# A change to a kernel

A Trainium2 kernel in Tile. Each change is traced through the code before it is run; then its result is given, and at the end why.

## The inputs

From the reference program:

~~~python
D_MODEL = 1024
BATCH = 1
SEQ = 256
DEPTH = 2
N_A = DEPTH // 2
N_B = DEPTH - N_A
N_HEADS = 8
HEAD_DIM = D_MODEL // (2 * N_HEADS)
V_DIM = 2 * HEAD_DIM
CONV_WIDTH = 3
N_GROUPS = 4
EXPERTS_PER_GROUP = 4
N_EXPERTS = N_GROUPS * EXPERTS_PER_GROUP
TOP_K = 2
D_EXPERT = D_MODEL // 2
Q_BLOCK = 128
EPS = 1e-6
NEG_INF = -1e30
kernel_name = "yoco_shortconv_diffattn_hmoe_adaln"
_drawn_inputs = setup_inputs
def setup_inputs(seed: int = 0) -> dict:
    key = jax.random.key(seed)
    ks = iter(jax.random.split(key, 40))
    D = D_MODEL
    f32 = jnp.float32
    def nrm(shape, s):
        return jax.random.normal(next(ks), shape, f32) * s
    return {
        "x": nrm((BATCH, SEQ, D), 1.0),
        "c": nrm((BATCH, D), 1.0),
        "mod_w": nrm((DEPTH, D, 6 * D), 0.5 * D ** -0.5),
        "mod_b": nrm((DEPTH, 6 * D), 0.02),
        "norm_mix_g": 1.0 + nrm((DEPTH, D), 0.02),
        "norm_ffn_g": 1.0 + nrm((DEPTH, D), 0.02),
        "conv_in_w": nrm((N_A, D, 3 * D), D ** -0.5),
        "conv_w": nrm((N_A, CONV_WIDTH, D), CONV_WIDTH ** -0.5),
        "conv_b": nrm((N_A, D), 0.02),
        "conv_out_w": nrm((N_A, D, D), D ** -0.5),
        "kv_mod_w": nrm((D, 2 * D), 0.5 * D ** -0.5),
        "kv_mod_b": nrm((2 * D,), 0.02),
        "kv_norm_g": 1.0 + nrm((D,), 0.02),
        "kv_w": nrm((D, 2 * D), D ** -0.5),
        "q_w": nrm((N_B, D, D), D ** -0.5),
        "lam_q1": nrm((N_B, HEAD_DIM), 0.1),
        "lam_k1": nrm((N_B, HEAD_DIM), 0.1),
        "lam_q2": nrm((N_B, HEAD_DIM), 0.1),
        "lam_k2": nrm((N_B, HEAD_DIM), 0.1),
        "subln_g": 1.0 + nrm((N_B, V_DIM), 0.02),
        "o_w": nrm((N_B, D, D), D ** -0.5),
        "router_group_w": nrm((DEPTH, D, N_GROUPS), D ** -0.5),
        "router_group_b": nrm((DEPTH, N_GROUPS), 0.01),
        "router_exp_w": nrm((DEPTH, D, N_EXPERTS), D ** -0.5),
        "router_exp_b": nrm((DEPTH, N_EXPERTS), 0.01),
        "exp_w1": nrm((DEPTH, N_EXPERTS, D, D_EXPERT), D ** -0.5),
        "exp_w3": nrm((DEPTH, N_EXPERTS, D, D_EXPERT), D ** -0.5),
        "exp_w2": nrm((DEPTH, N_EXPERTS, D_EXPERT, D), D_EXPERT ** -0.5),
        "final_norm_g": 1.0 + nrm((D,), 0.02),
    }
def setup_inputs(seed=0):
    import zlib
    import numpy as np
    out = dict(_drawn_inputs(seed))
    spreads = {}
    factors = {'norm_mix_g': 3.212,
     'norm_ffn_g': 3.769,
     'conv_b': 6.073,
     'kv_mod_b': 5.704,
     'kv_norm_g': 8.0,
     'lam_q1': 4.506,
     'lam_k1': 5.762,
     'lam_q2': 4.751,
     'lam_k2': 8.0,
     'subln_g': 7.807,
     'router_group_b': 6.49,
     'router_exp_b': 7.587,
     'final_norm_g': 2.743}
    for name, (base, spread) in spreads.items():
        noise = np.random.default_rng([zlib.crc32(name.encode()), seed]).standard_normal(out[name].shape)
        drawn = base * np.exp(spread * noise) if base else spread * noise
        out[name] = __import__('jax').numpy.asarray(drawn.astype(out[name].dtype))
    for name, factor in factors.items():
        out[name] = (out[name] * factor).astype(out[name].dtype)
    return out
~~~

## The kernel

This version passes the check below. Parts that the changes do not touch are left out, as marked.

~~~python
import math
from contextlib import ExitStack
import concourse.bass as bass
import concourse.tile as tile
from concourse import mybir
from concourse._compat import with_exitstack
from concourse.masks import make_identity
F32 = mybir.dt.float32
FR = mybir.dt.float32r
BF16 = mybir.dt.bfloat16
I32 = mybir.dt.int32
ALU = mybir.AluOpType
AF = mybir.ActivationFunctionType
AX = mybir.AxisListType
PSUM = bass.MemoryType.PSUM
D = 1024
S = 256
K = 8
NH = 8
NE = 16
CAP = 64
EPS = 1e-6
LAMBDA_INIT = 0.8 - 0.6 * math.exp(-0.3)
NW = 14
NT = 11
LA = 3
OV = 3, 6
TICK = 2
NG = 4
@with_exitstack
def tile_yoco_trunk(ctx: ExitStack, tc: tile.TileContext,
                    x, c, mod_w, mod_b, norm_mix_g, norm_ffn_g, conv_in_w, conv_w, conv_b,
                    conv_out_w, kv_mod_w, kv_mod_b, kv_norm_g, kv_w, q_w, lam_q1, lam_k1,
                    lam_q2, lam_k2, subln_g, o_w, router_group_w, router_group_b,
                    router_exp_w, router_exp_b, exp_w1, exp_w3, exp_w2, final_norm_g, out):
    nc = tc.nc
    PE, V, A, G = nc.tensor, nc.vector, nc.scalar, nc.gpsimd
    const = ctx.enter_context(tc.tile_pool(name="const", bufs=1))
    wp = ctx.enter_context(tc.tile_pool(name="wp", bufs=NW))
    bigp = ctx.enter_context(tc.tile_pool(name="bigp", bufs=5))
    rowp = ctx.enter_context(tc.tile_pool(name="rowp", bufs=2))
    p2k = ctx.enter_context(tc.tile_pool(name="p2k", bufs=NT))
    p1 = ctx.enter_context(tc.tile_pool(name="p1", bufs=1))
    sm = ctx.enter_context(tc.tile_pool(name="sm", bufs=1))
    acc = ctx.enter_context(tc.tile_pool(name="acc", bufs=8, space=PSUM))
    ctx.enter_context(tc.manual_schedule())
    def ps(name):
        return acc.tile([128, 512], F32, name=name, tag="acc")
    def hi_part(hi, a):
        A.activation(hi, a, AF.Copy)
    def lo_part(eng, lo, a, hi):
        eng.tensor_tensor(lo, a, hi.bitcast(F32), op=ALU.subtract)
    def t2k(name, dt=F32, n=512):
        return p2k.tile([128, n], dt, name=name, tag="t2k")
    def pk(w):
        return w.rearrange("(p k) f -> p k f", p=128)
    def kp(w):
        return w.rearrange("(k p) f -> p k f", p=128)
    def half(h):
        return slice(512 * h, 512 * h + 512)
    stream = []
    def add(*ks, n=2):
        for i in range(n):
            for key, src in ks:
                m = src.shape[1] // n
                stream.append((key, i * m, src[:, i * m:i * m + m]))
    def mod_chunk(l, v, h):
        add((("mod", l, v, h), pk(mod_w[l][:, half(2 * v + h)])))
    def pair(l, n, last=False):
        es = (2 * n, 2 * n + 1)
        add(*((("w1", l, e), pk(exp_w1[l, e])) for e in es))
        add(*((("w3", l, e), pk(exp_w3[l, e])) for e in es), n=4 if last else 2)
        if last:
            for h in range(2):
                add(*((("w2", l, e, h), pk(exp_w2[l, e])[:, :, half(h)]) for e in es), n=2 + 2 * h)
        else:
            add(*((("w2", l, e), pk(exp_w2[l, e])) for e in es))
    for v in range(2):
        for h in range(2):
            mod_chunk(0, v, h)
    CIN = [(blk, j) for j in range(2) for blk in "cvb"]
    for i, (blk, j) in enumerate(CIN):
        s0 = 2 * "bcv".index(blk) + j
        add((("cin", blk, j), pk(conv_in_w[0][:, half(s0)])))
        mod_chunk(0, 2 + i // 2, i % 2)
    for h in range(2):
        add((("cout", h), kp(conv_out_w[0][:, half(h)])))
        mod_chunk(0, 5, h)
    for v in range(2):
        for h in range(2):
            add((("kvm", v, h), pk(kv_mod_w[:, half(2 * v + h)])))
    for n in range(8):
        pair(0, n)
    for h in range(4):
        add((("kv", h), pk(kv_w[:, half(h)])))
        if h < 2:
            mod_chunk(1, 0, h)
            if h == 1:
                mod_chunk(1, 1, 0)
        else:
            mod_chunk(1, (1, 2)[h - 2], (1, 0)[h - 2])
    for h, vs in enumerate((((2, 1),), ((3, 0), (3, 1)))):
        add((("q", h), pk(q_w[0][:, half(h)])))
        for v in vs:
            mod_chunk(1, *v)
    add(*((("o", h), kp(o_w[0][:, half(h)])) for h in range(2)))
    mod_chunk(1, 4, 0)
    mod_chunk(1, 4, 1)
    mod_chunk(1, 5, 0)
    mod_chunk(1, 5, 1)
    for n in range(8):
        pair(1, n, n == 7)
    where, size, tiles = {}, {}, {}
    for i, (key, k0, src) in enumerate(stream):
        where[key, k0] = i
        size[key] = src.shape[1]
    nxt = [0]
    part = [None, 2048]
    def upto(n):
        while nxt[0] < min(n, len(stream)):
            key, k0, src = stream[nxt[0]]
            kn, fn = src.shape[1:]
            if kn * fn < 2048:
                if part[1] == 2048:
                    part[:] = [wp.tile([128, 2048], F32, name="w"), 0]
                w = part[0][:, part[1]:part[1] + kn * fn].rearrange("p (n f) -> p n f", n=kn)
                part[1] += kn * fn
            else:
                w = wp.tile([128, kn, fn], F32, name="w")
            nc.sync.dma_start(w, src)
            tiles[key, k0] = w
            nxt[0] += 1
    def W(key, k, n=1):
        k0 = k - k % size[key]
        upto(where[key, k0] + 1)
        w = tiles[key, k0]
        return w[:, k - k0, :] if n == 1 else w[:, k - k0:k - k0 + n, :]
    prepared, order = {}, []
    def prepare(n):
        while len(prepared) < min(n, len(order)):
            kk = order[len(prepared)]
            w = W(*kk)
            hi, lo = t2k("whi", FR), t2k("wlo", FR)
            hi_part(hi, w)
            lo_part(V if kk[1] % 4 == 1 and kk[0] not in (("q", 1), ("o", 0), ("o", 1)) else G, lo, w, hi)
            prepared[kk] = hi, lo
    def parts(key, k):
        prepare(order.index((key, k)) + LA)
        return prepared[key, k]
    class Proj:
        def __init__(self, key, xh, xl, across, name):
            self.key, self.xh, self.xl, self.across = key, xh, xl, across
            self.p = [ps(name), ps(name)]
            if across:
                for p in self.p:
                    PE.matmul(p, lhsT=zero.to_broadcast([128, 128]), rhs=zero.to_broadcast([128, 512]),
                              start=True, stop=False)
        def step(self, k, tts=(0, 1)):
            wh, wl = parts(self.key, k)
            xh, xl = self.xh(k), self.xl(k)
            for i, (w, x) in enumerate(((wh, xh), (wh, xl), (wl, xh))):
                first, last = k + i == 0, k + i == K + 1
                if self.across:
                    for b in range(4):
                        PE.matmul(self.p[b // 2][:, 256 * (b % 2):256 * (b % 2) + 256],
                                  lhsT=w[:, 128 * b:128 * b + 128], rhs=x,
                                  start=False, stop=last and b % 2 == 1)
                else:
                    for tt in tts:
                        PE.matmul(self.p[tt], lhsT=x[:, 128 * tt:128 * tt + 128], rhs=w,
                                  start=first, stop=last)
    xs = const.tile([128, 2, D], F32, name="xs")
    for tt in range(2):
        nc.sync.dma_start(xs[:, tt], x[0, 128 * tt:128 * tt + 128, :])
    R = const.tile([42, 512], F32, name="R")
    rows = (
        (40, c, "o (r f) -> (o r) f"),
        (0, mod_b, "l (r f) -> (l r) f"),
        (24, kv_mod_b, "(r f) -> r f"),
        (28, norm_mix_g, "l (r f) -> (l r) f"),
        (32, norm_ffn_g, "l (r f) -> (l r) f"),
        (36, kv_norm_g, "(r f) -> r f"),
        (38, final_norm_g, "(r f) -> r f"),
    )
    for r, src, pat in rows:
        a = src.rearrange(pat, f=512)
        A.dma_start(R[r:r + a.shape[0], :], a)
    ident = const.tile([128, 128], F32, name="ident")
    make_identity(nc, ident)
    neghalf = const.tile([128, 16], F32, name="neghalf")
    G.memset(neghalf, -0.5)
    sel4 = const.tile([128, 1], F32, name="sel4")
    G.memset(sel4, 0.0)
    for j in range(4):
        G.memset(sel4[32 * j:32 * j + 1], 1.0)
    zero = const.tile([128, 1], BF16, name="zero")
    G.memset(zero, 0.0)
    ones = const.tile([128, 128], F32, name="ones")
    G.memset(ones, 1.0)
    iot = const.tile([128, 128], F32, name="iot")
    G.iota(iot, pattern=[[1, 128]], base=0, channel_multiplier=0,
           allow_small_or_imprecise_dtypes=True)
    tri = const.tile([128, 128], F32, name="tri")
# ... lines 204 to 206 left out
    low4 = const.tile([128, 4, 4], F32, name="low4")
# ... lines 208 to 210 left out
    tmp = bigp.tile([128, 2048], F32, name="tmp", tag="big")
# ... lines 212 to 219 left out
    rb = const.tile([128, 2, 20], F32, name="rb")
# ... lines 221 to 232 left out
    Rc = const.tile([128, K, 21], F32, name="Rc")
    V.tensor_copy(Rc, pcol[:, 0:21 * K].rearrange("p (k v) -> p k v", k=K))
    cact = const.tile([128, K], F32, name="cact")
    A.activation(cact, Rc[:, :, 20], AF.Silu)
    rw = const.tile([128, 2, K, 32], F32, name="rw")
# ... lines 238 to 241 left out
    def gemv_pe(key):
        p = ps("pg")
        for i in range(2):
            for j in range(4):
                PE.matmul(p[32 * j:32 * j + 32], lhsT=cact[:, 4 * i + j:4 * i + j + 1].to_broadcast([128, 32]), rhs=W(key, 4 * i + j),
                          start=i == 0, stop=i == 1)
        g = t2k("gsb")
        A.activation(g, p, AF.Copy)
        return g, sel4
    def gemv_v(key):
        g = t2k("gsb")
        def op(k):
            if k == 0:
                V.tensor_scalar(g, W(key, 0), cact[:, 0:1], None, op0=ALU.mult)
            else:
                V.scalar_tensor_tensor(g, W(key, k), cact[:, k:k + 1], g, op0=ALU.mult, op1=ALU.add)
        def add_bias(r):
            V.scalar_tensor_tensor(g[0:42], R, ident[0:42, r:r + 1], g[0:42], op0=ALU.mult, op1=ALU.add)
        return g, ones[:, 0:1], op, add_bias
    waiting, running, ready = [], [], []
    def step(n):
        for _ in range(n):
            if not running:
                if not waiting:
                    return
                t = waiting.pop(0)
                g, o, op, add_bias = gemv_v(t.next_key())
                ops = [lambda k=k, op=op: op(k) for k in range(K)]
                if isinstance(t, Row):
                    ops.append(lambda r=t.bias(len(t.part)), f=add_bias: f(r))
                running.extend([t, (g, o), ops])
            t, part, ops = running
            ops.pop(0)()
            if not ops:
                t.part.append(part)
                ready.append([t, 0])
                running.clear()
    def finish(age=0):
        while ready and ready[0][1] >= age:
            ready.pop(0)[0].finish()
    def tick(n):
        step(n)
        for t in ready:
            t[1] += 1
        finish(3)
    class Cols:
        def __init__(self, keys):
            self.keys, self.pc = list(keys), None
            self.part = []
        def next_key(self):
            return self.keys[len(self.part)]
        def finish(self):
            if self.pc is None:
                self.pc = sm.tile([128, K], F32, name="pcs", bufs=4)
                self.h = 0
            g, s = self.part[self.h]
            p = ps("pc")
            rng = slice(64 * self.h, 64 * self.h + 64)
            for k in range(K):
                PE.matmul(p[rng, k:k + 1], lhsT=g[:, k::8], rhs=s, start=True, stop=True)
            V.tensor_copy(self.pc[rng], p[rng, 0:K])
            self.h += 1
    class Row:
        def __init__(self, l, v):
            self.l, self.v = l, v
            self.row = rowp.tile([128, D], F32, name="row")
            self.part, self.h = [], 0
        def next_key(self):
            return "mod", self.l, self.v, len(self.part)
        def bias(self, h):
            return 12 * self.l + 2 * self.v + h
        def finish(self):
            g, s = self.part[self.h]
            p = ps("pr")
            if s is sel4:
                row_bias(p, self.bias(self.h), start=True, stop=False)
            PE.matmul(p, lhsT=s.to_broadcast([128, 128]), rhs=g, start=s is not sel4, stop=True)
            A.activation(self.row[:, half(self.h)], p, AF.Copy)
            self.h += 1
    def pe_start(task):
        task.part.append(gemv_pe(task.next_key()))
    def at_once(task):
        pe_start(task)
        task.finish()
    def mod_cols(l, v):
        return Cols([("mod", l, v, h) for h in range(2)])
    def shift_scale(prefix, csh, csc, v, gidx):
        sh = const.tile([128, K], F32, name=prefix + "sh")
        V.tensor_add(sh, csh.pc, Rc[:, :, v])
        gsc = const.tile([128, K], F32, name=prefix + "gs")
        V.scalar_tensor_tensor(gsc, csc.pc, 1.0, Rc[:, :, v + 1], op0=ALU.add, op1=ALU.add)
        V.tensor_mul(gsc, gsc, Rc[:, :, gidx])
        return sh, gsc
    def row_bias(p, r, **kw):
        PE.matmul(p, lhsT=ident[0:42, r:r + 1].to_broadcast([42, 128]), rhs=R, **kw)
    class Norm:
        def __init__(self):
            self.ss = sm.tile([128, 2, 2], F32, name="ss", bufs=2)
        def square(self, tt, h):
            A.activation(t2k("sq"), xs[:, tt, half(h)], AF.Square, accum_out=self.ss[:, tt, h:h + 1])
        def rstd(self):
            ms = sm.tile([128, 2], F32, name="ms", bufs=2)
            V.tensor_add(ms, self.ss[:, :, 0], self.ss[:, :, 1])
            V.tensor_scalar(ms, ms, 1.0 / D, EPS, op0=ALU.mult, op1=ALU.add)
            rstd = sm.tile([128, 2], F32, name="rstd", bufs=2)
            G.tensor_tensor(rstd, ms, neghalf[:, 0:2], op=ALU.pow)
            return rstd
        def apply(self):
            rstd = self.rstd()
            xn = bigp.tile([128, 2, D], F32, name="xn", tag="big")
            V.tensor_scalar(xn[:, 0], xs[:, 0], rstd[:, 0:1], None, op0=ALU.mult)
            A.activation(xn[:, 1], xs[:, 1], AF.Copy, scale=rstd[:, 1:2])
            return xn
    def transposed(xn, k2):
        p = ps("ph")
        for kk in range(2):
            for tt in range(2):
                PE.transpose(p[:, 256 * kk + 128 * tt:256 * kk + 128 * tt + 128],
                             xn[:, tt, 2 * k2 + kk::8], ident)
        return p
    def pairs(p):
        return p.rearrange("p (k t) -> p k t", k=2)
    def modulate(h, mod, k, on_v, src=None):
        sh, gsc = mod
        src = h if src is None else src
        if on_v:
            V.tensor_scalar(h, src, gsc[:, k:k + 1], sh[:, k:k + 1], op0=ALU.mult, op1=ALU.add)
        else:
            A.activation(h, src, AF.Identity, scale=gsc[:, k:k + 1], bias=sh[:, k:k + 1])
    def split(xh, xl, x, eng):
        hi_part(xh, x)
        lo_part(eng, xl, x, xh)
    def route(l, hT, fill):
# ... lines 375 to 379 left out
        lq = p2k.tile([128, S], F32, name="lq", tag="t2k")
# ... lines 381 to 385 left out
        lg = sm.tile([128, 2, 20], F32, name="lg")
# ... lines 387 to 392 left out
        ahead = p1.tile(b4, F32, name="ahead", tag="ohc", bufs=4)
        tie = p1.tile(b4, F32, name="tie", tag="ohc", bufs=4)
# ... lines 395 to 398 left out
        rank = sm.tile([128, 2, 20], F32, name="rank")
        V.tensor_reduce(rank.rearrange("p t (g e) -> p (t g) e", e=4), ahead, axis=AX.X, op=ALU.add)
        ohg = sm.tile([128, 2, 4], F32, name="ohg")
        V.tensor_scalar(ohg, rank[:, :, 0:4], 1.0, None, op0=ALU.is_lt)
        sel = sm.tile([128, 3, NE], F32, name="sel")
# ... lines 404 to 413 left out
        m5 = sm.tile([128, 10, 1], F32, name="m5")
        V.tensor_reduce(m5, r4, axis=AX.X, op=ALU.max)
        ex = sm.tile([128, 2, 20], F32, name="ex")
# ... lines 417 to 421 left out
        posm = sm.tile([128, 2, NE], F32, name="posm")
# ... lines 423 to 426 left out
        def weights():
            V.scalar_tensor_tensor(ex[:, :, 4:20], rank[:, :, 4:20], 2.0, ex[:, :, 4:20],
                                   op0=ALU.is_lt, op1=ALU.mult)
            den = sm.tile([128, 2, 5], F32, name="den")
# ... lines 431 to 434 left out
            comb = sm.tile([128, 2, NE], F32, name="comb")
# ... lines 436 to 441 left out
    def most(tot):
        pp = ps("pp")
        PE.matmul(pp[:, 0:16], lhsT=ones, rhs=tot, start=True, stop=True)
        cnt = sm.tile([128, 1], F32, name="cnt")
        V.tensor_reduce(cnt, pp[:, 0:16], axis=AX.X, op=ALU.max)
        cnti = sm.tile([128, 1], I32, name="cnti")
        V.tensor_copy(cnti, cnt)
        return cnti
    class Gather:
        def __init__(self, m, xhl, posm, comb, mod):
            self.m, self.xhl, self.comb, self.mod = m, xhl, comb, mod
            self.oh = p1.tile([128, 2, 4, CAP], FR, name="ohe")
            for tt in range(2):
                V.tensor_tensor(self.oh[:, tt], iot[:, None, 0:CAP].to_broadcast([128, 4, CAP]),
                                posm[:, tt, 4 * m:4 * m + 4][:, :, None].to_broadcast([128, 4, CAP]),
                                op=ALU.is_equal)
            self.xg = bigp.tile([128, K, 4 * CAP], F32, name="xg", tag="big")
# ... lines 459 to 472 left out
        def back(self):
            oh = self.oh.bitcast(F32)
            self.st = p2k.tile([128, 2, S], FR, name="sct", tag="t2k")
            self.cs = sm.tile([128, 2], F32, name="cs", bufs=2)
            p, pc = ps("psc"), ps("pcs")
            for i in range(2):
                o = [oh[:, tt, 2 * i:2 * i + 2].rearrange("p e s -> p (e s)") for tt in range(2)]
                for tt in range(2):
                    PE.transpose(p[:, 256 * i + 128 * tt:256 * i + 128 * tt + 128], o[tt], ident)
                e = 4 * self.m + 2 * i
                for tt in range(2):
                    PE.matmul(pc[:, 2 * i:2 * i + 2], lhsT=o[tt], rhs=self.comb[0][:, tt, e:e + 2],
                              start=tt == 0, stop=tt == 1)
            A.activation(self.st, p.rearrange("p (i t) -> p i t", i=2), AF.Copy)
            for i in range(2):
                r = slice(64 * i, 64 * i + 64)
                A.activation(self.cs[r], pc[r, i:4:2], AF.Copy)
    def moe_up(l, n, xg, nm, mid=None):
        es = (2 * n, 2 * n + 1)
        p = ps("p" + nm)
        for k in range(K):
            for i in range(2):
                c = 64 * (2 * (n % 2) + i)
                PE.matmul(p[64 * i:64 * i + 64], lhsT=xg[:, k, c:c + 64],
                          rhs=W((nm, l, es[i]), k), start=k == 0, stop=k == K - 1)
            if k == 3 and mid is not None:
                mid()
        return p
    def moe_hid(pw1, pw3):
        s = t2k("silu")
        A.activation(s, pw1, AF.Silu)
        V.tensor_mul(s, s, pw3)
        return s
    def moe_hid_T(hid):
        p = ps("pht")
        for k in range(4):
            PE.transpose(p[:, 128 * k:128 * k + 128], hid[:, k::4], ident)
        hT = p2k.tile([128, 4, 128], F32, name="hidT", tag="t2k")
        A.activation(hT, p.rearrange("p (k s) -> p k s", k=4), AF.Copy)
        return hT
    def moe_down(l, n, hT, cs, row, st):
        es = (2 * n, 2 * n + 1)
        ys = []
        py = [ps("py") for _ in range(2)]
        last = l == 1 and n == 7
        for h, k in [(h, k) for h in range(2) for k in range(4)]:
            for i in range(2):
                w = W(("w2", l, es[i], h), k) if last else W(("w2", l, es[i]), k)[:, half(h)]
                PE.matmul(py[h][64 * i:64 * i + 64], lhsT=hT[:, k, 64 * i:64 * i + 64],
                          rhs=w, start=k == 0, stop=k == 3)
            if last and (h, k) == (1, 1):
                moe_scatter(ys, st, then1, (0,))
            if k == 3:
                y = t2k("y")
                V.scalar_tensor_tensor(y, py[h], cs[:, n % 2:n % 2 + 1], row[:, half(h)],
                                       op0=ALU.mult, op1=ALU.mult)
                if n == 7:
                    ys.append((y,))
                else:
                    ys.append((t2k("yh", FR), t2k("yl", FR)))
                    split(*ys[h], y, G)
        return ys, st
    def moe_scatter(ys, st, then=None, hs=(0, 1)):
        for h in hs:
            for tt in range(2):
                p = ps("psx")
                sel = st[:, 128 * tt:128 * tt + 128]
                if len(ys[h]) == 1:
                    PE.matmul(p, lhsT=sel.bitcast(F32), rhs=ys[h][0], start=True, stop=True)
                else:
                    for i, v in enumerate(ys[h]):
                        PE.matmul(p, lhsT=sel, rhs=v, start=i == 0, stop=i == 1)
                V.tensor_add(xs[:, tt, half(h)], xs[:, tt, half(h)], p)
                if then is not None:
                    then(tt, h)
    def moe_overflow(l, xhl, posm, comb, cnti, sh, gsc, row):
        v = nc.values_load(cnti[0:1, 0:1], min_val=0, max_val=S)
        with tc.If(v > CAP):
            with tc.For_i(0, NE, 1) as ei:
                pc = sm.tile([128, 2, 1], F32, name="ovp")
                cc = sm.tile([128, 2, 1], F32, name="ovc")
                V.tensor_copy(pc, posm[:, :, bass.ds(ei, 1)])
                V.tensor_copy(cc, comb[:, :, bass.ds(ei, 1)])
                pb = sm.tile([128, 2, 1], F32, name="ovb")
                oh = p1.tile([128, 2, 128], FR, name="ovo", tag="ohe")
                sc = p1.tile([128, 2, 128], F32, name="ovs", tag="ohc", bufs=4)
                xg = bigp.tile([128, K, 128], F32, name="ovx", tag="big")
                st = p2k.tile([128, S], F32, name="ovst", tag="t2k")
                wt = wp.tile([128, 2 * D], F32, name="w")
                wt2 = wp.tile([128, D], F32, name="w")
                shd = p2k.tile([128, 2, 128], F32, name="ovsl", tag="t2k")
                s, hd = shd[:, 0], shd[:, 1]
                y = t2k("ovy0"), t2k("ovy1")
                for b in range(2):
                    lo = CAP + 128 * b
                    V.tensor_scalar(pb, pc, float(-lo), None, op0=ALU.add)
                    for tt in range(2):
                        V.tensor_scalar(oh[:, tt], iot[:, 0:128], pb[:, tt], None, op0=ALU.is_equal)
                        V.tensor_scalar(sc[:, tt], oh[:, tt].bitcast(F32), cc[:, tt], None, op0=ALU.mult)
                    for k4 in range(2):
                        p = ps("ovg")
                        for kk in range(4):
                            for i, a in enumerate(xhl):
                                for tt in range(2):
                                    PE.matmul(p[:, 128 * kk:128 * kk + 128],
                                              lhsT=a[:, tt, 4 * k4 + kk::8], rhs=oh[:, tt],
                                              start=i + tt == 0, stop=i + tt == 2)
                        for kk in range(4):
                            k = 4 * k4 + kk
                            V.tensor_scalar(xg[:, k], p[:, 128 * kk:128 * kk + 128],
                                            gsc[:, k:k + 1], sh[:, k:k + 1],
                                            op0=ALU.mult, op1=ALU.add)
                    p = ps("ovt")
                    for tt in range(2):
                        PE.transpose(p[:, 128 * tt:128 * tt + 128], sc[:, tt], ident)
                    V.tensor_copy(st, p[:, 0:S])
                    py = [ps("ovy"), ps("ovy")]
                    for fb in range(4):
                        fs = slice(128 * fb, 128 * fb + 128)
                        w1 = wt[:, 0:D].rearrange("p (k f) -> p k f", k=K)
                        w3 = wt[:, D:2 * D].rearrange("p (k f) -> p k f", k=K)
                        w2 = wt2
                        nc.sync.dma_start(w1, exp_w1[l, bass.ds(ei, 1), :, fs].rearrange(
                            "e (p k) f -> p (e k) f", p=128))
                        nc.sync.dma_start(w3, exp_w3[l, bass.ds(ei, 1), :, fs].rearrange(
                            "e (p k) f -> p (e k) f", p=128))
                        nc.sync.dma_start(w2, exp_w2[l, bass.ds(ei, 1), fs, :].rearrange(
                            "e p f -> p (e f)"))
                        p = ps("ovh")
                        for j, w in enumerate((w1, w3)):
                            for k in range(K):
                                PE.matmul(p[:, 128 * j:128 * j + 128], lhsT=w[:, k, :],
                                          rhs=xg[:, k, :], start=k == 0, stop=k == K - 1)
                        A.activation(s, p[:, 0:128], AF.Silu)
                        V.tensor_mul(hd, s, p[:, 128:256])
                        for h in range(2):
                            PE.matmul(py[h], lhsT=hd, rhs=w2[:, half(h)],
                                      start=fb == 0, stop=fb == 3)
                    for h in range(2):
                        V.tensor_mul(y[h], py[h], row[:, half(h)])
                    for h in range(2):
                        for tt in range(2):
                            p = ps("ovsx")
                            PE.matmul(p, lhsT=st[:, 128 * tt:128 * tt + 128], rhs=y[h],
                                      start=True, stop=True)
                            V.tensor_add(xs[:, tt, half(h)], xs[:, tt, half(h)], p)
    def moe(l, norm, sh, gsc, row, fill, then):
        xn = norm.apply()
        fill()
        hT = bigp.tile([128, K, S], F32, name="hT", tag="big")
        for k2 in range(K // 2):
            p = transposed(xn, k2)
            for kk in range(2):
                modulate(hT[:, 2 * k2 + kk], (sh, gsc), 2 * k2 + kk, kk == 0, p[:, 256 * kk:256 * kk + 256])
        xhl = [bigp.tile([128, 2, D], FR, name=n, tag="big") for n in ("xh", "xl")]
        for h in range(2):
            split(*(v[:, :, half(h)] for v in xhl), xn[:, :, half(h)], G)
        posm, comb, tot = route(l, hT, fill)
        comb = [comb]
        gs = {}
        def gather(n, stage):
            if n > 6:
                return
            if stage == 0:
                gs[n] = gs[n + 1] = Gather(n // 2, xhl, posm, comb, (sh, gsc))
            gs[n].part(stage)
        def rest():
            gather(0, 1)
            comb[0] = comb[0]()
        gather(0, 0)
        late = None
        for n in range(8):
            last = l == 1 and n == 7
            if last:
                upto(len(stream))
            g = gs[n]
            pw1 = moe_up(l, n, g.xg, "w1", rest if n == 0 else None)
            if n in (5, 6):
                fill()
            if last and late is not None:
                moe_scatter(*late)
            pw3 = moe_up(l, n, g.xg, "w3")
            hid = moe_hid(pw1, pw3)
            if late is not None and not last:
                moe_scatter(*late)
            if n == 0:
                fill()
                g.back()
            hT = moe_hid_T(hid)
            gather(n - n % 2 + 2, n % 2)
            late = moe_down(l, n, hT, g.cs, row, g.st[:, n % 2])
            if n % 2 and n < 7:
                gs[n + 1].back()
            if n == max(0, OV[l] - 2):
                cnti = most(tot)
            if l == 0 and n == 7:
                prepare(len(prepared) + 3)
            if n == OV[l]:
                moe_scatter(*late)
                late = None
                upto(len(stream) if l else where[("w1", l, 2 * n + 2), 0] + NW - 2)
                moe_overflow(l, xhl, posm, comb[0], cnti, sh, gsc, row)
        moe_scatter(*late, then, (1,) if l == 1 else (0, 1))
    norm = Norm()
    for tt in range(2):
        for h in range(2):
            norm.square(tt, h)
    xn = norm.apply()
    hT = bigp.tile([128, K, S], F32, name="hT", tag="big")
    for k2 in range(K // 2):
        A.activation(hT[:, 2 * k2:2 * k2 + 2], pairs(transposed(xn, k2)), AF.Copy)
    csh, csc = mod_cols(0, 0), mod_cols(0, 1)
    for t in (csh, csc):
        for _ in range(2):
            at_once(t)
    amod = shift_scale("a0", csh, csc, 0, 14)
    hTh, hTl = (bigp.tile([128, K, S], FR, name=n, tag="big") for n in ("hTh", "hTl"))
    for k in range(0, K, 2):
        for kk in (k, k + 1):
            modulate(hT[:, kk], amod, kk, kk % 3 != 2)
        split(hTh[:, k:k + 2], hTl[:, k:k + 2], hT[:, k:k + 2], V)
    lsum = const.tile([128, 2], F32, name="lsum")
    V.tensor_mul(lamv[:, 0:4:2], lamv[:, 0:4:2], lamv[:, 1:4:2])
    V.tensor_reduce(lsum, lamv[:, 0:4:2], axis=AX.X, op=ALU.add)
    pcv = ps("pcv")
    PE.transpose(pcv[:, 0:33], C33, ident[0:33, 0:33])
    cw = const.tile([128, 33], F32, name="cw")
    V.tensor_copy(cw, pcv[:, 0:33])
    rowa = Row(0, 2)
    csh, csc = mod_cols(0, 3), mod_cols(0, 4)
    waiting.extend(t for t in (rowa, csh, csc) for _ in range(2))
    yT = bigp.tile([128, K, S], F32, name="yT", tag="big")
    order.extend((("cin", *c), k) for c in CIN for k in range(K))
    order.extend((("cout", h), k) for h in range(2) for k in range(K))
    yTh, yTl = hTh, hTl
    for i, (blk, j) in enumerate(CIN):
        if blk == "c":
            czs = bigp.tile([128, 2, 4, S], F32, name="czs", tag="big")
            cs, zs = czs[:, 0], czs[:, 1]
        pr = Proj(("cin", blk, j), lambda k: hTh[:, k], lambda k: hTl[:, k], True, "pci")
        for k in range(K):
            pr.step(k)
            tick(1)
            if (blk, j) == ("b", 1) and k in (1, 3):
                split(yTh[:, k - 1:k + 1], yTl[:, k - 1:k + 1], yT[:, k - 1:k + 1], G)
        for b2 in range(2):
            pv = pr.p[b2].rearrange("p (b t) -> p b t", b=2)
            bs = slice(2 * b2, 2 * b2 + 2)
            if blk == "c":
                A.activation(cs[:, bs], pv, AF.Copy)
            elif blk == "v":
                V.tensor_mul(zs[:, bs], pv, cs[:, bs])
                for b in (2 * b2, 2 * b2 + 1):
                    ch = 4 * j + b
                    zc = cs[:, b]
                    V.tensor_scalar(zc, zs[:, b], cw[:, 16 + ch:17 + ch],
                                    cw[:, 24 + ch:25 + ch], op0=ALU.mult, op1=ALU.add)
                    for d in (1, 2):
                        t = 2 - d
                        V.scalar_tensor_tensor(zc[:, d:S], zs[:, b, 0:S - d], cw[:, 8 * t + ch:8 * t + ch + 1],
                                               zc[:, d:S], op0=ALU.mult, op1=ALU.add)
            else:
                V.tensor_mul(yT[:, 4 * j + 2 * b2:4 * j + 2 * b2 + 2], pv, cs[:, bs])
    for k in (4, 6):
        split(yTh[:, k:k + 2], yTl[:, k:k + 2], yT[:, k:k + 2], V)
    def residual(p, row, norm, tt, h):
        t = t2k("t")
        V.tensor_mul(t, p, row.row[:, half(h)])
        (V if h else G).tensor_tensor(xs[:, tt, half(h)], xs[:, tt, half(h)], t, op=ALU.add)
        norm.square(tt, h)
    step(100)
    finish()
    sh, gsc = shift_scale("f0", csh, csc, 3, 16)
    rowf = Row(0, 5)
    waiting.append(rowf)
    norm = Norm()
    for h in range(2):
        pr = Proj(("cout", h), lambda k: yTh[:, k], lambda k: yTl[:, k], False, "po")
        for k in range(K):
            pr.step(k)
            tick(1)
        for tt in range(2):
            residual(pr.p[tt], rowa, norm, tt, h)
    kvsh = Cols([("kvm", 0, h) for h in range(2)])
    kvsc = Cols([("kvm", 1, h) for h in range(2)])
    kvmod = []
    fl = [lambda: (pe_start(rowf), pe_start(kvsh)), lambda: pe_start(kvsh), lambda: pe_start(kvsc),
          lambda: (rowf.finish(), kvsh.finish(), kvsh.finish(), pe_start(kvsc), kvsc.finish(),
                   kvsc.finish(), kvmod.extend(shift_scale("kv", kvsh, kvsc, 12, 18)))]
    def fill0():
        if fl:
            fl.pop(0)()
    normB = Norm()
    order.extend((("kv", j), k) for j in range(4) for k in range(K))
    order.extend((("q", j), k) for j in range(2) for k in range(K))
    order.extend((("o", h), k) for k in range(6) for h in range(2))
    order.extend((("o", h), k) for h in range(2) for k in range(6, 8))
    moe(0, norm, sh, gsc, rowf.row, fill0, normB.square)
    xn = normB.apply()
    hh, hl, qh = (bigp.tile([128, K, S], dt, name=n, tag="big") for n, dt in (("hh", FR), ("hl", FR), ("qh", F32)))
    ph = [transposed(xn, k2) for k2 in range(K // 2)]
    kvh = []
    for k2 in range(K // 2 + 1):
        if k2 < K // 2:
            kvh.append(pairs(t2k("kvh")))
            for kk in range(2):
                modulate(kvh[k2][:, kk], kvmod, 2 * k2 + kk, True, ph[k2][:, 256 * kk:256 * kk + 256])
            hi_part(hh[:, 2 * k2:2 * k2 + 2], kvh[k2])
        if k2 > 0:
            ks = slice(2 * k2 - 2, 2 * k2)
            lo_part(V, hl[:, ks], kvh[k2 - 1], hh[:, ks])
    kT = bigp.tile([128, NH, S], F32, name="kT", tag="big")
    vv = bigp.tile([128, 2, D], F32, name="vv", tag="big")
    scratch = wp.tile([128, 2048], F32, name="w")
    prb = scratch[:, 0:1536].rearrange("p (h i n) -> p h i n", h=2, i=2)
    dist, maskb = scratch[:, 1536:1792], scratch[:, 1792:2048]
    G.iota(dist, pattern=[[-1, S]], base=128, channel_multiplier=1,
           allow_small_or_imprecise_dtypes=True)
    G.tensor_scalar(maskb, dist, 0.0, -8e30, op0=ALU.is_lt, op1=ALU.mult)
    G.tensor_scalar(dist, dist, -8.0, None, op0=ALU.mult)
    G.tensor_tensor(dist, dist, maskb, op=ALU.add)
    csh, csc = mod_cols(1, 0), mod_cols(1, 1)
    rowa = Row(1, 2)
    fsh, fsc = mod_cols(1, 3), mod_cols(1, 4)
    waiting.extend(t for t in (csh, csc, rowa, fsh, fsc)[:NG] for _ in range(2))
    for j in range(4):
        pr = Proj(("kv", j), lambda k: hh[:, k], lambda k: hl[:, k], j < 2, "pkv")
        for k in range(K):
            pr.step(k)
            tick(1 + k % 2 if j < 3 else 1)
            if j == 0 and k < K // 2:
                A.activation(qh[:, 2 * k:2 * k + 2], pairs(ph[k]), AF.Copy)
            if (j, k) == (3, 0):
                while len(csc.part) < 2:
                    step(1)
                finish()
                qmod = shift_scale("a1", csh, csc, 6, 15)
                for kk in range(K):
                    modulate(qh[:, kk], qmod, kk, kk % 3 != 2)
            if j == 3:
                if k % 2 == 1:
                    hi_part(hh[:, k - 1:k + 1], qh[:, k - 1:k + 1])
                elif k > 1:
                    lo_part(V, hl[:, k - 2:k], qh[:, k - 2:k], hh[:, k - 2:k])
        if j == 3:
            lo_part(V, hl[:, 6:8], qh[:, 6:8], hh[:, 6:8])
        for u in range(2):
            if j < 2:
                h = 4 * j + 2 * u
                A.activation(kT[:, h:h + 2], pr.p[u].rearrange("p (b t) -> p b t", b=2), AF.Copy)
            else:
                A.activation(vv[:, u, half(j - 2)], pr.p[u], AF.Copy)
    nlam = sm.tile([128, 1], F32, name="nlam")
    V.scalar_tensor_tensor(nlam, lsum[:, 1:2], -LAMBDA_INIT, lsum[:, 0:1], op0=ALU.add, op1=ALU.subtract)
    subc = sm.tile([128, 1], F32, name="subc")
    V.tensor_scalar(subc, cw[:, 32:33], 1.0 - LAMBDA_INIT, None, op0=ALU.mult)
    qT = bigp.tile([128, NH, S], F32, name="qT", tag="big")
    oT, oTh, oTl = kT, hh, hl
    cols = {1: slice(0, 256), 0: slice(256, 384)}
    scs, sts, aTs, pos, ons = {}, {}, {}, {}, {}
    def q_chunk(j):
        return Proj(("q", j), lambda k: hh[:, k], lambda k: hl[:, k], True, "pq")
    def q_done(j, pr):
        for u in range(2):
            h = 4 * j + 2 * u
            A.activation(qT[:, h:h + 2], pr.p[u].rearrange("p (b t) -> p b t", b=2), AF.Copy)
    biases = {}
    def head_bias(h):
        biases[h] = p1.tile([128, S], F32, name="bias", tag="ohc", bufs=4)
        G.tensor_scalar(biases[h], dist, 2.0 ** (-8.0 * (h + 1) / NH), None, op0=ALU.mult)
    def scores(h):
        scs[h] = ps("psc0"), ps("psc1")
        for qb in (1, 0):
            for i, p in enumerate(scs[h]):
                PE.matmul(p[:, cols[qb]], lhsT=qT[64 * i:64 * i + 64, h, 128 * qb:128 * qb + 128],
                          rhs=kT[64 * i:64 * i + 64, h, 0:128 * (qb + 1)], start=True, stop=True)
    def biased(h):
        pr = prb[:, h % 2]
        st = sts[h] = sm.tile([128, 4, 4], F32, name="sms", bufs=4)
        for qb in (1, 0):
            for i, p in enumerate(scs[h]):
                V.tensor_tensor_reduce(pr[:, i, cols[qb]], p[:, cols[qb]], biases[h][:, S - 128 * (qb + 1):S],
                                       scale=0.125, scalar=-3.0e38, op0=ALU.add, op1=ALU.max,
                                       accum_out=st[:, 0, 2 * qb + i:2 * qb + i + 1])
        V.tensor_scalar(st[:, 1], st[:, 0], -1.0, None, op0=ALU.mult)
    def exps(h):
        pr, st = prb[:, h % 2], sts[h]
        for qb in (1, 0):
            for i in range(2):
                c = 2 * qb + i
                A.activation(pr[:, i, cols[qb]], pr[:, i, cols[qb]], AF.Exp, bias=st[:, 1, c:c + 1],
                             accum_out=st[:, 2, c:c + 1])
    def combine(h):
        pr, st = prb[:, h % 2], sts[h]
        V.reciprocal(st[:, 3], st[:, 2])
        V.scalar_tensor_tensor(st[:, 1, 0:2], st[:, 3, 1:4:2], nlam, st[:, 2, 0:4:2], op0=ALU.mult, op1=ALU.mult)
        for qb in (1, 0):
            V.scalar_tensor_tensor(pr[:, 0, cols[qb]], pr[:, 1, cols[qb]], st[:, 1, qb:qb + 1],
                                   pr[:, 0, cols[qb]], op0=ALU.mult, op1=ALU.add)
    def probs_T(h):
        p = ps("paT")
        for b in range(3):
            PE.transpose(p[:, 128 * b:128 * b + 128], prb[:, h % 2, 0, 128 * b:128 * b + 128], ident)
        aT = p2k.tile([128, 3, 128], F32, name="aT", tag="t2k")
        A.activation(aT, p[:, 0:384].rearrange("p (b q) -> p b q", b=3), AF.Copy)
        aTs[h] = aT
    def attend(h):
        aT = aTs[h]
        po = pos[h] = ps("poo")
        hs = slice(128 * h, 128 * h + 128)
        PE.matmul(po[:, 0:128], lhsT=aT[:, 2], rhs=vv[:, 0, hs], start=True, stop=True)
        PE.matmul(po[:, 128:256], lhsT=aT[:, 0], rhs=vv[:, 0, hs], start=True, stop=False)
        PE.matmul(po[:, 128:256], lhsT=aT[:, 1], rhs=vv[:, 1, hs], start=False, stop=True)
        o = ons[h] = p1.tile([128, 2, 128], F32, name="on", tag="ohc", bufs=4)
        for t in range(2):
            A.activation(o[:, t], po[:, 128 * t:128 * t + 128], AF.Square,
                         scale=sts[h][:, 3, 2 * t:2 * t + 1], accum_out=sts[h][:, 0, t:t + 1])
    def head_rstd(h):
        st = sts[h]
        V.tensor_scalar(st[:, 0, 0:2], st[:, 0, 0:2], 1.0 / 128, EPS, op0=ALU.mult, op1=ALU.add)
        G.tensor_tensor(st[:, 1, 2:4], st[:, 0, 0:2], neghalf[:, 0:2], op=ALU.pow)
        G.tensor_tensor(st[:, 0, 2:4], st[:, 1, 2:4], st[:, 3, 0:4:2], op=ALU.mult)
    def head_norm(h):
        for t in range(2):
            A.activation(ons[h][:, t], pos[h][:, 128 * t:128 * t + 128], AF.Copy,
                         scale=sts[h][:, 0, 2 + t:3 + t])
    def head_T(h):
        p = ps("pot")
        for t in range(2):
            PE.transpose(p[:, 128 * t:128 * t + 128], ons[h][:, t], ident)
        V.tensor_scalar(oT[:, h], p[:, 0:S], subc, None, op0=ALU.mult)
    def head_hi(h):
        hi_part(oTh[:, h], oT[:, h])
    def head_lo(h):
        lo_part(V, oTl[:, h], oT[:, h], oTh[:, h])
    def when(f, h):
        if 0 <= h < NH:
            f(h)
    pq = q_chunk(0)
    head_bias(0)
    for k in range(K):
        pq.step(k)
        tick(1)
    q_done(0, pq)
    pq = q_chunk(1)
    norm = Norm()
    for i in range(NH + 2):
        if i == 4:
            q_done(1, pq)
            po2 = [Proj(("o", h), lambda k: oTh[:, k], lambda k: oTl[:, k], False, "po") for h in range(2)]
        if i < 4:
            f = [lambda k=k: pq.step(k) for k in (2 * i, 2 * i + 1)]
        else:
            f = [lambda h=h: po2[h].step(i - 4) for h in range(2)]
        if i == 4:
            f.pop(0)()
# ... lines 929 to 942 left out
        if i >= 8:
            pe_start(fsc)
        when(head_T, i - 2)
        tick(TICK)
        f[0]()
    head_hi(NH - 1)
    head_lo(NH - 1)
    step(100)
    finish()
    fsc.finish()
    fsc.finish()
    sh, gsc = shift_scale("f1", fsh, fsc, 9, 17)
    for h in range(2):
        for tt in range(2):
            for k in (6, 7):
                po2[h].step(k, (tt,))
            residual(po2[h].p[tt], rowa, norm, tt, h)
    rowf = Row(1, 5)
    frow = rowp.tile([128, D], F32, name="row")
    def final_row(h):
        p = ps("pf")
        row_bias(p, 38 + h, start=True, stop=True)
        A.activation(frow[:, half(h)], p, AF.Copy)
    fl1 = [lambda: (pe_start(rowf), pe_start(rowf)), rowf.finish, lambda: None, rowf.finish,
           lambda: final_row(0), lambda: final_row(1)]
    def fill1():
        if fl1:
            fl1.pop(0)()
    ss = sm.tile([128, 2, 2], F32, name="ss", bufs=2)
    ms = sm.tile([128, 2], F32, name="ms", bufs=2)
    def then1(tt, h):
        A.activation(t2k("sq"), xs[:, tt, half(h)], AF.Square, accum_out=ss[:, tt, h:h + 1])
        if h == 0:
            G.tensor_tensor(xs[:, tt, half(0)], xs[:, tt, half(0)], frow[:, half(0)], op=ALU.mult)
            return
        if tt == 0:
            return
        rstd = sm.tile([128, 2], F32, name="rstd", bufs=2)
# ... lines 981 to 985 left out
        o = bigp.tile([128, 2, D], F32, name="xo", tag="big")
        for t in range(2):
            V.scalar_tensor_tensor(o[:, t, half(1)], xs[:, t, half(1)], rstd[:, t:t + 1], frow[:, half(1)],
                                   op0=ALU.mult, op1=ALU.mult)
            A.activation(o[:, t, half(0)], xs[:, t, half(0)], AF.Copy, scale=rstd[:, t:t + 1])
            for h2 in (1, 0):
                nc.sync.dma_start(out[0, 128 * t:128 * t + 128, half(h2)], o[:, t, half(h2)])
    moe(1, norm, sh, gsc, rowf.row, fill1, then1)
_INS = ['x', 'c', 'mod_w', 'mod_b', 'norm_mix_g', 'norm_ffn_g', 'conv_in_w', 'conv_w', 'conv_b',
        'conv_out_w', 'kv_mod_w', 'kv_mod_b', 'kv_norm_g', 'kv_w', 'q_w', 'lam_q1', 'lam_k1',
        'lam_q2', 'lam_k2', 'subln_g', 'o_w', 'router_group_w', 'router_group_b',
        'router_exp_w', 'router_exp_b', 'exp_w1', 'exp_w3', 'exp_w2', 'final_norm_g']
_OUTS = [((1, 256, 1024), 'float32')]
def kernel(**inputs):
# ... lines 1000 to 1006 left out
    for name in _INS:
        a = _np.ascontiguousarray(inputs[name])
        arrays[f"in_{name}_dram"] = a
        args.append(nc.dram_tensor(f"in_{name}_dram", a.shape, _mybir.dt.from_np(a.dtype),
                                   kind="ExternalInput").ap())
    for i, (shape, dtype) in enumerate(_OUTS):
        args.append(nc.dram_tensor(f"out_{i}_dram", shape, _mybir.dt.from_np(_np.dtype(dtype)),
# ... lines 1014 to 1019 left out
~~~

## The check

Each version is built for the chip and then run in the instruction-level simulator with its race detector on. The run must end, and the outputs must be finite and agree with the reference within bounds. A version can fail by a data race, a semaphore race, a deadlock, NaN or inf, wrong values, a read of memory that it has not written, or a refusal by the build. The simulator fills memory that was never written with NaN and refuses most reads of bytes that still belong to an earlier tile. Tile gives a tile its slot at its first write; tiles of one tag take their slots in the order in which the code first writes them, while other ready work may be reordered; a deadlock over slots is found when the kernel is built.

## Change 1, to the kernel above

~~~diff
--- before.py
+++ after.py
@@ -86,11 +86,10 @@
     for h in range(2):
         add((("cout", h), kp(conv_out_w[0][:, half(h)])))
         mod_chunk(0, 5, h)
-    for v in range(2):
-        for h in range(2):
-            add((("kvm", v, h), pk(kv_mod_w[:, half(2 * v + h)])))
     for n in range(8):
         pair(0, n)
+        if n < 4:
+            add((("kvm", n // 2, n % 2), pk(kv_mod_w[:, half(n)])))
     for h in range(4):
         add((("kv", h), pk(kv_w[:, half(h)])))
         if h < 2:
@@ -649,6 +648,7 @@
             pw1 = moe_up(l, n, g.xg, "w1", rest if n == 0 else None)
             if n in (5, 6):
                 fill()
+            step(4 if n else 0)
             if last and late is not None:
                 moe_scatter(*late)
             pw3 = moe_up(l, n, g.xg, "w3")
@@ -659,8 +659,10 @@
                 fill()
                 g.back()
             hT = moe_hid_T(hid)
+            step(4 if n else 0)
             gather(n - n % 2 + 2, n % 2)
             late = moe_down(l, n, hT, g.cs, row, g.st[:, n % 2])
+            finish()
             if n % 2 and n < 7:
                 gs[n + 1].back()
             if n == max(0, OV[l] - 2):
@@ -756,9 +758,8 @@
     kvsh = Cols([("kvm", 0, h) for h in range(2)])
     kvsc = Cols([("kvm", 1, h) for h in range(2)])
     kvmod = []
-    fl = [lambda: (pe_start(rowf), pe_start(kvsh)), lambda: pe_start(kvsh), lambda: pe_start(kvsc),
-          lambda: (rowf.finish(), kvsh.finish(), kvsh.finish(), pe_start(kvsc), kvsc.finish(),
-                   kvsc.finish(), kvmod.extend(shift_scale("kv", kvsh, kvsc, 12, 18)))]
+    fl = [lambda: pe_start(rowf), lambda: None, lambda: None, rowf.finish,
+          lambda: kvmod.extend(shift_scale("kv", kvsh, kvsc, 12, 18))]
     def fill0():
         if fl:
             fl.pop(0)()
@@ -767,6 +768,7 @@
     order.extend((("q", j), k) for j in range(2) for k in range(K))
     order.extend((("o", h), k) for k in range(6) for h in range(2))
     order.extend((("o", h), k) for h in range(2) for k in range(6, 8))
+    waiting.extend([kvsh, kvsh, kvsc, kvsc])
     moe(0, norm, sh, gsc, rowf.row, fill0, normB.square)
     xn = normB.apply()
     hh, hl, qh = (bigp.tile([128, K, S], dt, name=n, tag="big") for n, dt in (("hh", FR), ("hl", FR), ("qh", F32)))
~~~

### Trace

1. The hunks in order.
 - Stream: the four `kvm` chunks leave their place before `pair(0, 0)`; one now follows each of pairs 0 to 3. This touches the order of tag `w` in pool `wp`, NW=14.
 - `moe`, after w1: `step(4 if n else 0)`, VectorE reads of `w` tiles into a `gsb` tile of tag `t2k`.
 - `moe`, after `moe_hid_T`: a second `step(4 if n else 0)`. After `moe_down`: `finish()`, which takes an `acc` bank and writes `pcs`.
 - `fl`: the kvm `pe_start` and `finish` calls go; five entries remain, with `shift_scale("kv", ...)` as the fifth.
 - `waiting.extend([kvsh, kvsh, kvsc, kvsc])` before `moe(0, ...)`.

2. Tile sizes in the stream. A kvm chunk is [128, 8, 512]; `add` with n=2 gives two pieces of [128, 4, 512], 2048 elements, so two `w` tiles. A pair of layer 0 has 4 tiles of w1, 4 of w3 and 4 of w2 (each [128, 2, 1024]), so 12. Numbered from pair 0: pair 0 is 0..11, kvm(0,0) 12..13, pair 1 14..25, kvm(0,1) 26..27, pair 2 28..39, kvm(1,0) 40..41, pair 3 42..53, kvm(1,1) 54..55, pair 4 56..67.

3. Is the queue empty when the four entries are appended? `step(100)` drained the earlier ones. Then `waiting.append(rowf)` adds one Row chunk of 8+1 ops, and the two cout projections give 16 ticks of one op. Nine are used, and `finish(3)` retires the chunk within the rest. The lists are empty, so the kvm work begins with the first `step(4)` at n=1.

4. Which chunk is consumed when? `gemv_v` makes 8 ops for a Cols task. At n=1 the first step does k=0..3 of kvm(0,0) and the second k=4..7, after which it goes to `ready` and `finish()` takes it. So n=1 consumes tiles 12..13, n=2 consumes 26..27, n=3 consumes 40..41, and n=4 consumes 54..55. Each Cols finishes with h=0 then h=1, matching `self.part[self.h]`. kvsc is complete after n=4.

5. Is the modulation built before its inputs exist? The `fill()` calls printed are one at the start of `moe`, one at n=0, and those at n=5 and n=6; those inside `route` are left out. The passing code put `rowf.finish` fourth, and `moe_down` at n=0 reads `row`, which fits a fourth call no later than n=0 and a fifth at n=5. `pcs` of kvsc is written at n=4. With that count the fifth entry has its data; the count itself rests partly on lines not shown.

6. Ordinary slot reuse at the early trips. Tile 12, 14 back from tile 26, is read in n=1's first step; tile 13, 14 back from tile 27, in n=1's second step. Both loads are requested only by n=2's work. At n=2, w1 needs tiles up to 31; tile 17, 14 back, w1 of pair 1, is already read. The streaming itself never asks for a tile whose predecessor 14 back is read later in the program.

7. The overflow point is a different user of the same pool. `OV = 3, 6`, so in layer 0 it runs at n=3, by:
 `upto(len(stream) if l else where[("w1", l, 2 * n + 2), 0] + NW - 2)`
 For n=3 the key is ("w1", 0, 8), index 56; 56 + 12 = 68, so everything through tile 67 is loaded. Before the change every tile under that index was already read, so 12 tiles were held and 2 of 14 slots stood free for `wt` and `wt2` inside `moe_overflow`, both `wp.tile(..., name="w")`.

8. What is held now? Tiles 56..67 are all for n=4, unread: 12. Are tiles 54..55, kvm(1,1), read by this point? By step 4 the two steps of n=3 work on kvm(1,0), 8 ops exactly, and the key ("kvm", 1, 1) is first requested by `W(key, 0)` in n=4's first step. `finish()` at n=3 adds no read of them. So 54 and 55 are unread too: 14 held, the whole of `wp`.

9. Do these 14 loads themselves get slots? Tiles 54..67 replace 40..53. Tiles 40..41 are read by n=3's steps and 42..53 by n=3's matmuls, all earlier in the program. They load.

10. Then comes `wt`, first written by `nc.sync.dma_start(w1, exp_w1[l, bass.ds(ei, 1), ...])` within `tc.If` and `tc.For_i`. It needs a slot; the oldest holder is tile 54, and `wt2` would need that of 55. Their readers are `V.tensor_scalar(g, W(key, 0), ...)` and the `scalar_tensor_tensor` ops of n=4, which stand after the `If` in VectorE's order. A conditional block is scheduled as one unit that nothing outside may interleave with, and VectorE has work inside it, such as `V.tensor_mul(hd, s, p[:, 128:256])`, that depends on the weights `wt` holds. So the block waits for a release that follows the block. Freeing by any holder rather than the oldest does not help: 55..67 are also read only after the block. Could an untaken branch save it? The slot must be found while the body is scheduled, whatever the run-time count, so the data do not matter.

11. Remaining places. `gsb` at n=1..4 lives from the first step to `finish()`. Tiles of `t2k` first written in between are silu, hidT, two of y and four of yh/yl, 8 of 11 slots plus `sct`, which is held; earlier y tiles are read by `moe_scatter(*late)` before the new ones. Lines of `Gather.part` are left out, so that total is not formed. `finish()` takes one `acc` bank briefly and its matmuls are followed by the copy out. `s` is `ones[:, 0:1]`, written at setup. In layer 1 the lists are empty after `step(100)`, `finish()` and the direct `fsc` calls, so the new steps do nothing there, and overflow at n=6 keeps its old count.

12. Weighing. Operands are legal and kvm values would be computed correctly. The certain fault is at layer 0, n=3: 14 unread stream tiles fill `wp` and two overflow tiles ask for more, with the releasing reads behind the block. This holds on every schedule and would be met when the slots are allotted, before any simulated value. The forecast is a deadlock over the slots of tag `w`, found by the build.

Verdict before the run: it deadlocks (chance of passing: 4 in 100).

### Result

The version deadlocked.

~~~text
DeadlockException: Deadlock detected!
Tile w_2439 (needed by I-2417, BassTileConditionalBlock from kernel.py::549) is waiting for a slot of tag 'w' (without tag= or offset=, a tile's tag is its name) of pool 'wp' (bufs=14); all of that tag's slots are held by w_2375, w_2377, w_2379, w_2381, w_2383, w_2385, w_2387, w_2389, w_2391, w_2393, w_2395, w_2397, w_2399, w_2401.
If the tiles on a line above must be live at the same time, raise bufs= for their tag or give some of them another tag.
  line 1017, in kernel: with _tile.TileContext(nc) as tc:
~~~

## Trying a fix

Steps 8 and 10 found this: `w_2439`, needed by conditional block I-2417, is an overflow weight tile, and the 14 holders `w_2375` to `w_2401` are stream tiles 54..67. Loading two tiles fewer leaves 66 and 67 until after the block.

~~~diff
--- before.py
+++ after.py
@@ -673,5 +673,5 @@
                 moe_scatter(*late)
                 late = None
-                upto(len(stream) if l else where[("w1", l, 2 * n + 2), 0] + NW - 2)
+                upto(len(stream) if l else where[("w1", l, 2 * n + 2), 0] + NW - 4)
                 moe_overflow(l, xhl, posm, comb[0], cnti, sh, gsc, row)
         moe_scatter(*late, then, (1,) if l == 1 else (0, 1))
~~~

The limit becomes 56 + 10 = 66, so tiles 54..65 hold 12 slots and those of 52 and 53, read by n=3's matmuls, serve `wt` and `wt2`. Tiles 66 and 67 are requested at n=4 and can take the slots freed by the block. Layer 1 keeps its branch. The remaining risk is a hidden `t2k` shortage: `gsb` is added, while `Gather.part` is partly left out; no printed order closes a cycle there. Chance of passing: 88 in 100.

The patched version passed the check.

The pass confirms that two unloaded tiles are enough to free slots for `wt` and `wt2`, and that the `t2k` shortage feared around `Gather.part` does not stop this build; the patched version was not run on a chip. No line of the definition of `Gather.part` is printed, so it is not left out only in part. The patch cures the fault for the check and keeps the change whole. It gives up loading 66 and 67 ahead of the block.

## Why change 1 failed

The reserve in `NW - 2` is counted from the first w1 tile of the next pair, so it holds only where everything streamed before that pair has been read by the overflow point. Here `tc.manual_schedule()` keeps every engine in the written order and Tile schedules a conditional block whole, so no later read can free a slot for it. Before the change every `kvm` chunk preceded `pair(0, 0)` and was read in time.

On a chip. The build stops while the instructions are being ordered, so no program exists and nothing reaches a chip.

The trace in hindsight. Steps 7, 8 and 10 decided it, and the message and the patched version's pass bear them out.

Step 5 rested on the `fill()` calls in left-out lines of `route`, and step 11 left the `t2k` total open because the lines of `Gather.part` are left out. The failing build stopped on tag `w` and settled neither the `t2k` total nor any value. The patched version keeps those parts of the change and passes, so the modulation is built in time, the values agree and `t2k` does not deadlock, although the left-out counts remain unprinted.

To carry over. When a weight stream is reordered around a prefetch that fills a pool up to a fixed reserve, count the tiles loaded but still unread at that point. Include any chunk whose reader stands behind a conditional block that takes slots of the same tag.
